# A change to a kernel

A Trainium2 kernel in Tile for eight cores. Each change is traced through the code before it is run; then its result is given, and at the end why.

## The inputs

From the reference program:

~~~python
D_MODEL = 1024
BATCH = 1
SEQ = 512
DEPTH = 2
GRID_W = 64
MEM_LEN = 256
HEAD_DIM = 64
NA_HEADS = 6
NA_WIDTH = NA_HEADS * HEAD_DIM
HY_WIDTH = 256
DIL_HEADS = 6
DIL_WIDTH = DIL_HEADS * HEAD_DIM
MIX_WIDTH = NA_WIDTH + HY_WIDTH + DIL_WIDTH
IN_COLS = 3 * MIX_WIDTH
NA_ROWS = 8
NA_COLS = 16
HY_SHORT = 3
HY_BANDS = 16
HY_EMB = 2 * HY_BANDS + 1
HY_FILTER_W = 64
HY_SHORT_DECAY_PCT = 0.3
HY_LONG_DECAY_PCT = 1.5
HY_TARGET = 1e-2
DIL_CONFIGS = ((128, 1), (512, 4), (2048, 16))
T5_BUCKETS = 32
T5_MAX_DIST = 1024
XA_HEADS = 4
XA_HEAD_DIM = D_MODEL // XA_HEADS
FFN_HIDDEN = 2816
RMS_EPS = 1e-6
NEG_INF = -1e30
FFN1_PRE, FFN1_POST, MIX_PRE, MIX_GROUP, MIX_POST, XA_PRE, XA_MEM, XA_POST, FFN2_PRE, FFN2_POST = range(10)
N_NORMS = 10
kernel_name = "hybrid_natten_hyena_dilated_encoder"
~~~

The reference program's inputs, by name, type and shape, before any split over the cores:

~~~text
x: bfloat16 [1, 512, 1024]
mem: bfloat16 [1, 256, 1024]
norm_g: bfloat16 [2, 10, 1024]
w_in: bfloat16 [2, 1024, 3072]
w_out: bfloat16 [2, 1024, 1024]
na_rpb: bfloat16 [2, 6, 15, 31]
t5_table: bfloat16 [32, 6]
hy_conv_w: bfloat16 [2, 3, 768]
hy_conv_b: bfloat16 [2, 768]
hy_f_w1: bfloat16 [2, 33, 64]
hy_f_b1: bfloat16 [2, 64]
hy_f_w2: bfloat16 [2, 64, 64]
hy_f_b2: bfloat16 [2, 64]
hy_f_w3: bfloat16 [2, 64, 64]
hy_f_b3: bfloat16 [2, 64]
hy_f_w4: bfloat16 [2, 64, 512]
hy_freq: bfloat16 [2, 64]
hy_decay: bfloat16 [2, 512]
hy_skip: bfloat16 [2, 256]
xa_wq: bfloat16 [2, 1024, 1024]
xa_wkv: bfloat16 [2, 1024, 2048]
xa_wo: bfloat16 [2, 1024, 1024]
ffn_w_in: bfloat16 [2, 2, 1024, 5632]
ffn_w_out: bfloat16 [2, 2, 2816, 1024]
~~~

## The kernel

This version passes the check below. Parts that the changes do not touch are left out, as marked.

~~~python
import math
import ml_dtypes
import numpy as np
import concourse.bass as bass
from concourse import mybir
F32 = mybir.dt.float32
BF = mybir.dt.bfloat16
AF = mybir.ActivationFunctionType
ALU = mybir.AluOpType
AX = mybir.AxisListType
GROUPS = [list(range(8))]
ALL = ("core_a", "core_b", "hbm")
NEG = -1e30
EPS = 1e-6
L = 512
def input_shard_spec():
    return {
        "x": (None, ALL, None),
        "ffn_w_out": (None, None, ALL, None),
    }
def _bf(a):
    return np.ascontiguousarray(np.asarray(a, np.float32).astype(ml_dtypes.bfloat16))
def _t5_bucket(rel):
    half, exact = 16, 8
    n = np.abs(rel)
    far = exact + (np.log(np.maximum(n, 1) / exact) / math.log(1024 / exact) * (half - exact)).astype(np.int32)
    far = np.minimum(far, half - 1)
    return (np.where(rel > 0, half, 0) + np.where(n < exact, n, far)).astype(np.int32)
def _constants():
# ... lines 30 to 39 left out
    C, S = np.cos(ang), np.sin(ang)
    def tiles(a):
        return a.reshape(4, 128, 512).transpose(1, 0, 2)
    c["dft"] = _bf(np.concatenate([tiles(C), tiles(S), tiles(C.T), tiles(S.T)], axis=1))
    tl = np.linspace(0.0, 1.0, L, dtype=np.float32)[:, None]
    bands = np.linspace(1e-4, 15, 16, dtype=np.float32)[None, :]
    a = np.float32(2.0 * math.pi / L) * np.arange(L, dtype=np.float32)[:, None] * bands
    z = np.concatenate([tl, np.cos(a), -np.sin(a)], axis=-1).astype(np.float32)
    c["zfeat"] = np.ascontiguousarray(z.T)
    c["tneg"] = np.ascontiguousarray(-tl[:, 0].reshape(4, 128).T)
    r = np.arange(15)[:, None]
    e = np.arange(128)[None, :]
# ... lines 52 to 66 left out
    m = np.concatenate([m[::-1], m[::-1]], axis=0)
    c["namask"] = _bf(np.stack([m if i < 6 else np.zeros_like(m) for i in range(8)]))
    return c
def kernel(tc, ins, outs):
# ... lines 71 to 74 left out
    ENG = mybir.EngineType
# ... lines 76 to 80 left out
    ):
        def ld(o, i):
            return nc.sync.dma_start(out=o, in_=i)
        def ldp(o, i):
            return nc.gpsimd.dma_start(out=o, in_=i)
        def mm(name="mm"):
            return pp.tile([128, 512], F32, name=name, tag="mm", bufs=5)
        def sm(name="sm"):
            return pp.tile([128, 512], F32, name=name, tag="sm", bufs=1)
        def tpt(shape, dt=BF):
            return pp.tile(shape, dt, name="tp", tag="tp", bufs=2)
        xb = [cp.tile([128, 256], BF, name="xb%d" % a) for a in range(2)]
        def load_x(a):
            xsrc = ins["x"][0]
            ld(xb[a][:], bass.AP(tensor=xsrc.tensor, offset=xsrc.offset + a * 32 * 1024, ap=[[256, 4], [1024, 32], [1, 256]]))
        ng = ins["norm_g"]
        gv = {}
        def load_g(l, *ns):
            for n in ns:
                t = sp.tile([128, 256], BF, name="gv", tag="gv", bufs=8)
                src = ng[l, n:n + 1, :]
                ld(t[:], bass.AP(tensor=src.tensor, offset=src.offset, ap=[[256, 4], [0, 32], [1, 256]]))
                gv[l, n] = t
        load_x(0)
        pair = cp.tile([128, 128], F32, name="pair")
# ... lines 106 to 108 left out
        idfl = cp.tile([128, 256], BF, name="idfl")
        ld(idfl[:], cst["idfl"][:, :])
        ident, flip = idfl[:, 0:128], idfl[:, 128:256]
        def load_wi(l, i, gate=False):
            wi = wp.tile([128, 8, 704], BF, name="wi", tag="wi", bufs=2)
            if gate:
                nc.vector.memset(wi[0:1, 0, 0:2], 0.0)
            wsrc = ins["ffn_w_in"][l, i].rearrange("(kt p) c -> p kt c", p=128)
            for part in range(2):
                for gu in range(2):
                    for h in range(2):
                        k0 = h * 4 + part * 2
                        ld(wi[:, k0:k0 + 2, gu * 352:(gu + 1) * 352],
                           wsrc[:, k0:k0 + 2, bass.ds(pid * 352 + gu * 2816, 352)])
            return wi
        def load_wo(l, i):
            wo = wp.tile([128, 3, 1024], BF, name="wo", tag="wo", bufs=2)
            src = ins["ffn_w_out"][l, i]
            for m, R in enumerate((128, 128, 96)):
                for c in range(2):
                    ld(wo[0:R, m, c * 512:(c + 1) * 512], src[m * 128:m * 128 + R, c * 512:(c + 1) * 512])
            return wo
        def load_ffn(l, i, gate=False):
            return load_wi(l, i, gate), load_wo(l, i)
        def load_mix(l):
            wm = wp.tile([128, 8, 480], BF, name="wm", tag="wm", bufs=1)
# ... lines 135 to 145 left out
        def load_sq(late, name, src):
            w = late.tile([128, 8, 1024], BF, name=name, tag=name, bufs=1)
            s = src.rearrange("(kt p) c -> p kt c", p=128)
            for k in range(8):
                for c in range(2):
                    ld(w[:, k, c * 512:(c + 1) * 512], s[:, k, c * 512:(c + 1) * 512])
            return w
        CC = {}
        def send(o, i, **kw):
            s = CC["sems"].pop(0)
            inc = CC["cc"].remote_dma_broadcast_einops(o, i, remote_sem=s, **kw)
            CC["cc"].wait_inc(s, inc, acquire=[o])
        def collective(outs_, n):
            CC["ctx"] = tc.collective(replica_groups=GROUPS, shared_outs=outs_, sems=n)
            CC["cc"] = CC["ctx"].__enter__()
            CC["sems"] = list(CC["cc"].sems)
        def end_collective():
            CC["ctx"].__exit__(None, None, None)
        evs = [[cp.tile([128, 8, 256], BF, name="ev%d%d" % (k, a)) for a in range(2)] for k in range(2)]
        recv = [cp.tile([128, 8, 256], BF, name="recv%d" % a) for a in range(2)]
        yrA = cp.tile([64, 8, 96], BF, name="yrA")
        yrB = cp.tile([64, 8, 64], BF, name="yrB")
        Mx = cp.tile([128, 8, 1024], BF, name="Mx")
        Vx = cp.tile([128, 8, 1024], BF, name="Vx")
        mhalf = cp.tile([128, 3], F32, name="mhalf")
        nc.vector.memset(mhalf[:], -0.5)
        X = [cp.tile([128, 256], F32, name="X%d" % a) for a in range(2)]
        res = [xb[0], xb[1]]
        def rpow(ss, dst_name="r"):
            st = pp.tile([128, 1], F32, name="st", tag="sm", bufs=1)
            nc.tensor.matmul(st[:], lhsT=pair[:], rhs=ss[:], start=True, stop=True)
            e = sp.tile([128, 1], F32, name="e")
            nc.vector.tensor_scalar(out=e[:], in0=st[:], scalar1=EPS, scalar2=None, op0=ALU.add)
            r = sp.tile([128, 1], F32, name="r")
            nc.gpsimd.tensor_tensor(out=r[:], in0=e[:], in1=mhalf[:, 0:1], op=ALU.pow)
            return r
        def post_steps(f, a, l, n, fscale, gscale, dst=None, fine=False):
            ss = sp.tile([128, 1], F32, name="ss")
            junk = sp.tile([128, 256], BF, name="junk")
            nc.scalar.activation(out=junk[:], in_=f[:, 0:256], func=AF.Square, scale=fscale / 32.0, accum_out=ss[:])
            fg = sp.tile([128, 256], F32, name="fg", tag="fg", bufs=2)
            nc.vector.scalar_tensor_tensor(out=fg[:], in0=f[:, 0:256], scalar=gscale, in1=gv[l, n][:], op0=ALU.mult, op1=ALU.mult)
            yield
            r = rpow(ss)
            if fine:
                yield
            d = X[a] if dst is None else dst
            nc.vector.scalar_tensor_tensor(out=d[:], in0=fg[:], scalar=r[:], in1=res[a][:], op0=ALU.mult, op1=ALU.add)
            res[a] = X[a]
        def pre_steps(a, l, n, box, fine=False):
            ss = sp.tile([128, 1], F32, name="ss")
            junk = sp.tile([128, 256], BF, name="junk")
            nc.vector.scalar_tensor_tensor(out=junk[:], in0=res[a][:], scalar=1.0 / 1024, in1=res[a][:], op0=ALU.mult, op1=ALU.mult, accum_out=ss[:])
            xg = sp.tile([128, 256], F32, name="xg", tag="fg", bufs=2)
            nc.vector.tensor_tensor(out=xg[:], in0=res[a][:], in1=gv[l, n][:], op=ALU.mult)
            yield
            r = rpow(ss)
            if fine:
                yield
            u = sp.tile([128, 256], BF, name="u", tag="u", bufs=2)
            nc.vector.tensor_scalar(out=u[:], in0=xg[:], scalar1=r[:], scalar2=None, op0=ALU.mult)
            yield
            box.append(transpose2(u, nc.vector.tensor_copy))
        def transpose2(u, copy):
            tp = tpt([128, 2, 128])
            for j in range(2):
                nc.tensor.transpose(tp[:, j, :], u[:, j * 128:(j + 1) * 128], ident)
            uT = sp.tile([128, 2, 128], BF, name="uT", tag="uT", bufs=3)
            copy(out=uT[:], in_=tp[:])
            return uT
        def pre_gather(a, l, n, ev, fine=False):
            box = []
            yield from pre_steps(a, l, n, box, fine)
            send(ev[a][:], box[0][:].rearrange("p a b -> p (a b)"), repeat="R p f -> S p R f")
        def evt(e, j, q):
            return e[:, :, j * 128 + q * 32:j * 128 + q * 32 + 32]
        def run(gen):
            for _ in gen or ():
                pass
        def merge(bulk, chain, at):
            for n, _ in enumerate(bulk):
                for _ in range(at.count(n)):
                    next(chain, None)
            run(chain)
        def both(*a, **k):
            run(both_steps(*a, **k))
        def both_steps(g0, g1, lag=0, rest_later=False):
            gens = [g0, g1]
            live = [True, True]
            for _ in range(lag):
                live[0] = live[0] and next(g0, "end") != "end"
                yield
            while live[0]:
                for k in range(2):
                    if live[k]:
                        live[k] = next(gens[k], "end") != "end"
                        yield
            if not rest_later:
                yield from g1
        ROWS = (128, 128, 96)
        def ffn_bulk(a, ev, wts, recv, hooks={}):
            def hook(k):
                for f in hooks.get((a, k), ()):
                    f()
            wi, wo = wts
            hT = sp.tile([128, 3, 2, 8, 16], BF, name="hT", tag="hT", bufs=2)
            for m in range(3):
                R = ROWS[m]
                acc = mm("acc")
                for gu in range(2):
                    c0 = gu * 352 + m * 128
                    n = 0
                    for j in range(2):
                        for q in range(4):
                            nc.tensor.matmul(acc[0:R, gu * 256:gu * 256 + 256], lhsT=wi[:, q * 2 + j, c0:c0 + R],
                                             rhs=evt(ev[a], j, q), start=(n == 0), stop=(n == 7))
                            n += 1
                    yield
                    if gu == 1:
                        th = sp.tile([128, 256], F32, name="th")
                        nc.scalar.activation(out=th[0:R, :], in_=acc[0:R, 0:256], func=AF.Tanh, scale=0.5)
                        aa = sp.tile([128, 256], F32, name="a")
                        nc.vector.scalar_tensor_tensor(out=aa[0:R, :], in0=th[0:R, :], scalar=1.0, in1=acc[0:R, 0:256], op0=ALU.add, op1=ALU.mult)
                        nc.vector.tensor_tensor(
                            out=hT[0:R, m].rearrange("p t s i -> p s t i"),
                            in0=aa[0:R, :].rearrange("p (s t i) -> p s t i", s=8, t=2),
                            in1=acc[0:R, 256:512].rearrange("p (s t i) -> p s t i", s=8, t=2), op=ALU.mult)
                    hook("g%d" % (m * 2 + gu))
                    if gu == 1:
                        yield
            part = sp.tile([128, 8, 256], BF, name="part%d" % a, tag="part%d" % a, bufs=1)
            pv = part[:].rearrange("p (q t) d -> p q t d", t=2)
            os = []
            def out_mm(n, ms):
                dh, tt = n // 2, n % 2
                for m in ms:
                    R = ROWS[m]
                    nc.tensor.matmul(os[n][:], lhsT=hT[0:R, m, tt].rearrange("p s i -> p (s i)"),
                                     rhs=wo[0:R, m, dh * 512:(dh + 1) * 512], start=(m == 0), stop=(m == 2))
            for n in range(3):
                os.append(mm("o"))
                out_mm(n, (0, 1))
            yield
            for n in range(4):
                dh, tt = n // 2, n % 2
                if n == 3:
                    os.append(mm("o"))
                out_mm(n, (2,) if n < 3 else (0, 1, 2))
                dst = pv[:, 2 * dh:2 * dh + 2, tt, :]
                ov = os[n][:].rearrange("p (q d) -> p q d", q=2)
                if tt == 0:
                    nc.scalar.copy(out=dst, in_=ov)
                else:
                    nc.vector.tensor_copy(out=dst, in_=ov)
                hook("o%d" % n)
                if tt == 1:
                    send(recv[a][dh * 64:(dh + 1) * 64], part[:, 4 * dh:4 * dh + 4, :], rearrange="R (S i) m d -> S (m i) R d")
                yield
            hook("end")
        def ffn_sum(a, l, npost, recv, dst=None):
            f = mm("f")
            for r8 in range(8):
                nc.tensor.matmul(f[:, 0:256], lhsT=ident, rhs=recv[a][:, r8, :], start=(r8 == 0), stop=(r8 == 7))
            yield from post_steps(f, a, l, npost, 0.5, 0.25, dst, fine=True)
        def ffn_chain(a, l, npost, recv, nl, npre, ev):
            yield from ffn_sum(a, l, npost, recv)
            yield from pre_gather(a, nl, npre, ev, fine=True)
        WA, WB = [], []
        msk = cp.tile([128, 64], BF, name="msk")
        P = {}
        def bias_loads(pr):
            na = pr.tile([90, 2, 128], BF, name="na_tab", bufs=1)
# ... lines 318 to 320 left out
            t5 = pr.tile([34, 6], BF, name="t5", bufs=1)
            nc.gpsimd.memset(t5[:], 1.0)
            ld(t5[0:32, :], ins["t5_table"][:, :])
            oh = pr.tile([34, 1920], BF, name="oh", tag="oh", bufs=1)
            ld(oh[:], cst["onehot"][:, :])
            ld(msk[:], cst["namask"][bass.ds(pid, 1)].rearrange("o p c -> (o p) c"))
            T = [nc.dram_tensor("bias_tab%d" % l, [12, 15, 128], BF) for l in range(2)]
            P.update(t5=t5, oh=oh, T=T, na=na, dt=pr.tile([6, 1920], BF, name="dil_tab", tag="dt", bufs=1))
        def bias_tab(q):
            o = sm("tab")
            nc.tensor.matmul(o[0:6, 0:480], lhsT=P["t5"][:], rhs=P["oh"][:, q * 480:(q + 1) * 480], start=True, stop=True)
            nc.vector.tensor_copy(out=P["dt"][:, q * 480:(q + 1) * 480], in_=o[0:6, 0:480])
        def bias_write():
            for l in range(2):
                ld(P["T"][l][0:6].rearrange("h r c -> (h r) c"), P["na"][:, l, :])
                ld(P["T"][l][6:12].rearrange("h r c -> h (r c)"), P["dt"][:])
        def bias_read():
            T = P["T"]
            for l in range(2):
                wa = cp.tile([128, 14, 64], BF, name="WA%d" % l)
# ... lines 341 to 344 left out
            wb = cp.tile([128, 10, 64], BF, name="WB")
# ... lines 346 to 350 left out
        BT = {}
        def bias_flip(l):
            t = WA[l]
            for c in range(2):
                o = pp.tile([128, 512], F32, name="flip", tag="tp", bufs=2)
                ov = o[:, 0:448].rearrange("p (a b) -> p a b", a=7)
                nc.tensor.matmul(ov, lhsT=flip, rhs=WA[l][:, c * 7:c * 7 + 7, :], start=True, stop=False)
                nc.tensor.matmul(ov, lhsT=flip, rhs=msk[:].unsqueeze(1).broadcast_to([128, 7, 64]), start=False, stop=True)
                nc.scalar.mul(out=t[:, c * 7:c * 7 + 7, :], in_=ov, mul=-1.0)
            BT["A", l] = t
        def bias_flip_b():
            t = WB[0]
            for c in range(2):
                o = pp.tile([128, 512], F32, name="flip", tag="tp", bufs=2)
                ov = o[:, 0:320].rearrange("p (a b) -> p a b", a=5)
                nc.tensor.matmul(ov, lhsT=flip, rhs=WB[0][:, c * 5:c * 5 + 5, :], start=True, stop=True)
                nc.scalar.mul(out=t[:, c * 5:c * 5 + 5, :], in_=ov, mul=-1.0)
            BT["B"] = t
        dft = cp.tile([128, 16, 512], BF, name="dft")
        cw = cp.tile([96, 2, 4], F32, name="cw")
        G1 = [cp.tile([128, 2, 4, 32], F32, name="G1_%d" % l) for l in range(2)]
        G2 = [cp.tile([128, 2, 4, 32], F32, name="G2_%d" % l) for l in range(2)]
        def dft_loads():
            for q in range(16):
                ld(dft[:, q, :], cst["dft"][:, q, :])
        def hy_loads(pr):
            zf = pr.tile([33, 512], F32, name="zf", bufs=1)
            ld(zf[:], cst["zfeat"][:, :])
            w1b = pr.tile([33, 2, 64], BF, name="w1b", bufs=1)
            ld(w1b[:], ins["hy_f_w1"].rearrange("l k n -> k l n"))
            bfv = pr.tile([128, 4], BF, name="bfv", bufs=1)
            for q, nm in enumerate(("hy_f_b1", "hy_f_b2", "hy_f_b3", "hy_freq")):
                ld(bfv[:, q:q + 1], ins[nm].rearrange("l (n o) -> (l n) o", o=1))
            P.update(h=zf, bfv=bfv, w1b=w1b)
        def hy_casts1(pr):
            fb = pr.tile([128, 4], F32, name="fb", bufs=1)
            nc.gpsimd.tensor_copy(out=fb[:], in_=P["bfv"][:])
            w1 = pr.tile([33, 128], F32, name="w1", bufs=1)
            nc.gpsimd.tensor_copy(out=w1[:], in_=P["w1b"][:].rearrange("k l n -> k (l n)"))
            P.update(fb=fb, w=[w1])
        def hy_loads2(pr):
            for nm in ("hy_f_w2", "hy_f_w3"):
                b = pr.tile([128, 128], BF, name=nm + "b", bufs=1)
# ... lines 394 to 397 left out
            w4b = pr.tile([128, 2, 2, 32], BF, name="w4b", bufs=1)
# ... lines 399 to 401 left out
            tneg = pr.tile([128, 4], F32, name="tneg", bufs=1)
            ldp(tneg[:], cst["tneg"][:, :])
            decb = pr.tile([128, 2, 2, 32], BF, name="decb", bufs=1)
            skb = pr.tile([128, 2, 32], BF, name="skb", bufs=1)
# ... lines 406 to 409 left out
            cwb = pr.tile([96, 2, 3], BF, name="cwb", bufs=1)
            cbb = pr.tile([96, 2], BF, name="cbb", bufs=1)
# ... lines 412 to 417 left out
        def hy_casts(pr):
            for nm in ("hy_f_w2", "hy_f_w3"):
                f = pr.tile([128, 128], F32, name=nm + "f", bufs=1)
                nc.gpsimd.tensor_copy(out=f[:], in_=P[nm][:])
                P["w"].append(f)
            w4 = pr.tile([128, 128], F32, name="w4", bufs=1)
            nc.gpsimd.tensor_copy(out=w4[:], in_=P["w4b"][:].rearrange("k a b c -> k (a b c)"))
            nc.gpsimd.tensor_copy(out=cw[:, :, 0:3], in_=P["cwb"][:])
            nc.gpsimd.tensor_copy(out=cw[:, :, 3:4], in_=P["cbb"][:].unsqueeze(2))
            sk = pr.tile([128, 2, 32], F32, name="sk", bufs=1)
            nc.gpsimd.tensor_scalar(out=sk[:], in0=P["skb"][:], scalar1=1.0 / 512, scalar2=None, op0=ALU.mult)
            P.update(w4=w4, sk=sk)
        def hy_decay(pr):
            absd = pr.tile([128, 128], F32, name="absd", bufs=1)
            dv = P["decb"][:].rearrange("p a b c -> p (a b c)")
            nc.vector.scalar_tensor_tensor(out=absd[:], in0=dv, scalar=-1.0, in1=dv, op0=ALU.mult, op1=ALU.max)
            E = pr.tile([128, 4, 128], F32, name="hyE", bufs=1)
            for tt in range(4):
                nc.scalar.activation(out=E[:, tt, :], in_=absd[:], func=AF.Exp, scale=P["tneg"][:, tt:tt + 1])
            P.update(E=E)
        def hy_mlp_a(pr, q):
            o = sm("mlp")
            nc.tensor.matmul(o[:], lhsT=P["w"][q][:], rhs=P["h"][:], start=True, stop=True)
            y = pr.tile([128, 512], F32, name="mlpy", tag="oh", bufs=1)
            nc.vector.tensor_scalar(out=y[:], in0=o[:], scalar1=P["fb"][:, q:q + 1], scalar2=P["fb"][:, 3:4], op0=ALU.add, op1=ALU.mult)
            k = pr.tile([128, 512], F32, name="mlpk", bufs=1)
            nc.vector.tensor_scalar(out=k[:], in0=y[:], scalar1=1.0 / (2 * math.pi), scalar2=12582912.0, op0=ALU.mult, op1=ALU.add)
            nc.vector.tensor_scalar(out=k[:], in0=k[:], scalar1=12582912.0, scalar2=None, op0=ALU.subtract)
            nc.vector.scalar_tensor_tensor(out=y[:], in0=k[:], scalar=-2 * math.pi, in1=y[:], op0=ALU.mult, op1=ALU.add)
            yc = pr.tile([128, 512], F32, name="mlpc", tag="hyhd", bufs=1)
            nc.vector.tensor_scalar(out=yc[:], in0=y[:], scalar1=math.pi, scalar2=-math.pi, op0=ALU.min, op1=ALU.max)
            P["y"] = yc
        def hy_mlp_b(pr):
            h = pr.tile([128, 512], F32, name="mlph", bufs=1)
            nc.scalar.activation(out=h[:], in_=P["y"][:], func=AF.Sin)
            P["h"] = h
        def hy_w4(pr):
            hd = pr.tile([128, 4, 2, 2, 32], F32, name="hyhd", tag="hyhd", bufs=1)
            hs = pr.tile([128, 2, 4, 64], BF, name="hyhs", bufs=1)
            o = mm("h4")
            for tt in range(4):
                nc.tensor.matmul(o[:, tt * 128:(tt + 1) * 128], lhsT=P["h"][:, tt * 128:(tt + 1) * 128], rhs=P["w4"][:], start=True, stop=True)
            nc.vector.tensor_tensor(out=hd[:].rearrange("p t a b c -> p (t a b c)"), in0=o[:], in1=P["E"][:].rearrange("p t c -> p (t c)"), op=ALU.mult)
            nc.vector.memset(hd[0:1, 0, :, 1, :], 0.0)
# ... lines 462 to 466 left out
        def hy_F():
            hs, sk = P["hs"], P["sk"]
            F = mm("Frs")
# ... lines 470 to 475 left out
            for l in range(2):
                fr = Fv[:, 0, :, l, :]
                fs = Fv[:, 1, :, l, :]
                for q in range(2):
                    nc.vector.scalar_tensor_tensor(out=G1[l][:, q], in0=fr, scalar=1.0 / 512, in1=sk[:, l, :].unsqueeze(1).broadcast_to([128, 4, 32]),
                                                   op0=ALU.mult, op1=ALU.add)
                    nc.scalar.mul(out=G2[l][:, q], in_=fs, mul=(-1.0 if q == 0 else 1.0) / 512)
        def mem_loads(pr):
            mb = pr.tile([128, 1024], BF, name="memb", bufs=1)
            src = ins["mem"][0]
            for c in range(2):
                ld(mb[:, c * 512:(c + 1) * 512], src[bass.ds((pid % 2) * 128, 128), c * 512:(c + 1) * 512])
            gm = []
            for l in range(2):
                g = pr.tile([128, 8], BF, name="gm%d" % l, bufs=1)
                ld(g[:], ng[l, 6].rearrange("(k p) -> p k", p=128))
                gm.append(g)
            P.update(mb=mb, gm=gm)
        def mem_norm(pr):
            mb = P["mb"]
            ms = pr.tile([128, 1], F32, name="memss", bufs=1)
            mn = pr.tile([128, 1024], BF, name="memn", tag="memn", bufs=1)
            nc.scalar.activation(out=mn[:], in_=mb[:], func=AF.Square, scale=1.0 / 32, accum_out=ms[:])
            nc.vector.tensor_scalar(out=ms[:], in0=ms[:], scalar1=EPS, scalar2=None, op0=ALU.add)
            mr = pr.tile([128, 1], F32, name="memr", bufs=1)
            nc.gpsimd.tensor_tensor(out=mr[:], in0=ms[:], in1=mhalf[:, 0:1], op=ALU.pow)
            nc.vector.tensor_scalar(out=mn[:], in0=mb[:], scalar1=mr[:], scalar2=None, op0=ALU.mult)
            P["mn"] = mn
            P["mT"] = pr.tile([128, 8, 128], BF, name="memT", bufs=1)
        def mem_T(k):
            tp = pp.tile([128, 4, 128], BF, name="memtp", tag="tp", bufs=2)
            for kk in range(4):
                nc.tensor.transpose(tp[:, kk, :], P["mn"][:, (k + kk) * 128:(k + kk + 1) * 128], ident)
            nc.vector.tensor_copy(out=P["mT"][:, k:k + 4, :], in_=tp[:])
        mg1 = cp.tile([128, 8, 128], BF, name="memg1")
        def mem_g(pr, l):
            mg = pr.tile([128, 8, 128], BF, name="memg0", tag="memn", bufs=1) if l == 0 else mg1
            nc.gpsimd.tensor_tensor(out=mg[:], in0=P["mT"][:], in1=P["gm"][l][:].unsqueeze(2).broadcast_to([128, 8, 128]), op=ALU.mult)
            P["mg%d" % l] = mg
        def xa_tiles():
            k0 = wp.tile([128, 8, 704], BF, name="kt0", tag="wi", bufs=2)[:].rearrange("p a b -> p (a b)")
            k1 = wp.tile([128, 3, 1024], BF, name="kt1", tag="wo", bufs=2)[:].rearrange("p a b -> p (a b)")
            v = lambda t: t.rearrange("p (k c) -> p k c", k=8)
            return dict(wk=v(k0[:, 0:2048]), wv=v(k0[:, 2048:4096]), wq=v(k1[:, 0:2048]), qt=[v(k0[:, 4096:5120]), v(k1[:, 2048:3072])])
        def xa_loads(l, V):
            for nm, src, off in (("wq", ins["xa_wq"], 0), ("wk", ins["xa_wkv"], 0), ("wv", ins["xa_wkv"], 1024)):
                w = src[l].rearrange("(kt p) c -> p kt c", p=128)
                for k in range(0, 8, 2):
                    ld(V[nm][:, k:k + 2, :], w[:, k:k + 2, bass.ds((pid // 2) * 256 + off, 256)])
        def xa_wo_load(l, late, V):
            w = late.tile([128, 2, 1024], BF, name="wov", tag="wov", bufs=1)
            for c in range(2):
                for h in range(2):
                    ld(w[:, c, h * 512:(h + 1) * 512], ins["xa_wo"][l][bass.ds((pid // 2) * 256 + c * 128, 128), h * 512:(h + 1) * 512])
            V["wo"] = w
        def xa_q(V):
            for c in range(2):
                tp = pp.tile([128, 8, 128], BF, name="qtp", tag="tp", bufs=2)
                for k in range(8):
                    nc.tensor.transpose(tp[:, k, :], V["wq"][:, k, c * 128:(c + 1) * 128], ident)
                (nc.scalar.copy if c == 0 else nc.vector.tensor_copy)(out=V["qt"][c], in_=tp[:])
                yield
        def xa_k(l, V):
            o = mm("kps")
            for w in range(2):
                for c in range(2):
                    for k in range(8):
                        nc.tensor.matmul(o[:, (w * 2 + c) * 128:(w * 2 + c + 1) * 128], lhsT=V["wv" if w else "wk"][:, k, c * 128:(c + 1) * 128],
                                         rhs=P["mg%d" % l][:, k, :], start=(k == 0), stop=(k == 7))
            kT = sp.tile([128, 2, 128], BF, name="xkT", bufs=1)
            nc.scalar.mul(out=kT[:], in_=o[:, 0:256].rearrange("p (c m) -> p c m", c=2), mul=1.0 / 16)
            vT = sp.tile([128, 2, 128], BF, name="xvT", bufs=1)
            nc.vector.tensor_copy(out=vT[:], in_=o[:, 256:512].rearrange("p (c m) -> p c m", c=2))
            V.update(kT=kT, vT=vT)
        def xa_m(V):
            V["M"] = sp.tile([128, 8, 256], BF, name="xM", tag="part0", bufs=1)[:].rearrange("p a b -> p (a b)")[:, 0:1024]
            for h in range(2):
                o = mm("mps")
                for k in range(4):
                    for c in range(2):
                        nc.tensor.matmul(o[:, k * 128:(k + 1) * 128], lhsT=V["qt"][c][:, h * 4 + k, :], rhs=V["kT"][:, c, :], start=(c == 0), stop=(c == 1))
                (nc.scalar.copy if h == 0 else nc.vector.tensor_copy)(out=V["M"][:, h * 512:(h + 1) * 512], in_=o[:])
        def xa_v(V):
            V["V"] = sp.tile([128, 8, 256], BF, name="xV", tag="part1", bufs=1)[:].rearrange("p a b -> p (a b)")[:, 0:1024]
            for h in range(2):
                o = mm("vps")
                for c in range(2):
                    nc.tensor.matmul(o[:], lhsT=V["vT"][:, c, :], rhs=V["wo"][:, c, h * 512:(h + 1) * 512], start=(c == 0), stop=(c == 1))
                (nc.scalar.copy if h == 0 else nc.vector.tensor_copy)(out=V["V"][:, h * 512:(h + 1) * 512], in_=o[:])
        def xa_send(V):
            send(Mx[:], V["M"], repeat="R p f -> S p R f")
            send(Vx[:], V["V"], repeat="R p f -> S p R f")
        def mix_tiles():
            t = {}
            for nm in ("kp", "qp", "vp", "hp"):
                t[nm] = mm(nm)
            return t
        def proj(a, ev, wm, T):
            for nm, c0, w in (("kp", 128, 128), ("qp", 0, 128), ("hp", 256, 96), ("vp", 352, 128)):
                n = 0
                dst = T[nm][0:w, :].rearrange("p (s a t) -> p s a t", s=8, a=2)[:, :, a, :]
                for j in range(2):
                    for q in range(4):
                        nc.tensor.matmul(dst, lhsT=wm[:, q * 2 + j, c0:c0 + w], rhs=evt(ev[a], j, q), start=(n == 0), stop=(n == 7))
                        n += 1
                yield
        def mix_core(l, T, hooks, yrA, yrB):
            def hook(k):
                for f in hooks.get(k, ()):
                    f()
            kp, qp, hp, vp = T["kp"], T["qp"], T["hp"], T["vp"]
            ysA = sp.tile([64, 8, 96], BF, name="ysA", bufs=1)
            ysB = sp.tile([64, 8, 64], BF, name="ysB", bufs=1)
            nc.gpsimd.memset(ysB[:], 0.0)
            va = sp.tile([128, 4, 2, 65], BF, name="va", bufs=1)
            nc.gpsimd.memset(va[:, :, :, 64:65], 1.0)
            kT = sp.tile([128, 512], BF, name="kT", bufs=1)
            qT = sp.tile([128, 512], BF, name="qT", bufs=1)
            vT = sp.tile([128, 512], BF, name="vT", tag="vx", bufs=1)
# ... lines 595 to 597 left out
            uc = sp.tile([128, 512], F32, name="uc", tag="uc", bufs=1)[0:96]
            H = {}
            def hy0():
                nc.vector.tensor_scalar(out=uc, in0=hp[0:96, :], scalar1=cw[:, l, 1:2], scalar2=cw[:, l, 3:4], op0=ALU.mult, op1=ALU.add)
                nc.vector.scalar_tensor_tensor(out=uc[:, 1:512], in0=hp[0:96, 0:511], scalar=cw[:, l, 0:1], in1=uc[:, 1:512], op0=ALU.mult, op1=ALU.add)
            def hy1():
                nc.vector.scalar_tensor_tensor(out=uc[:, 0:511], in0=hp[0:96, 1:512], scalar=cw[:, l, 2:3], in1=uc[:, 0:511], op0=ALU.mult, op1=ALU.add)
                z = sp.tile([64, 512], BF, name="z", bufs=1)
                nc.scalar.copy(out=z[32:64, :], in_=uc[64:96, :])
                nc.vector.tensor_tensor(out=z[0:32, :], in0=uc[32:64, :], in1=uc[0:32, :], op=ALU.mult)
                H["z"] = z
            def hy2():
                tz = pp.tile([128, 4, 64], BF, name="tz", tag="sm", bufs=1)
                for tt in range(4):
                    nc.tensor.transpose(tz[:, tt, :], H["z"][:, tt * 128:(tt + 1) * 128], ident[0:64, 0:64])
                zT = sp.tile([128, 4, 64], BF, name="zT", bufs=1)
                nc.vector.tensor_copy(out=zT[:], in_=tz[:])
                H["zT"] = zT
            def hy3():
                Z = pp.tile([128, 2, 4, 32], F32, name="Z", tag="sm", bufs=1)
# ... lines 618 to 621 left out
                T1 = sp.tile([128, 2, 4, 32], F32, name="T1", tag="th")
                T2 = sp.tile([128, 2, 4, 32], F32, name="T2", tag="a")
# ... lines 624 to 626 left out
                Y = sp.tile([128, 2, 4, 32], BF, name="Y", bufs=1)
                nc.vector.tensor_tensor(out=Y[:], in0=T1[:], in1=T2[:], op=ALU.add)
                H["Y"] = Y
            def hy4():
                yp = pp.tile([128, 4, 32], F32, name="yp", tag="sm", bufs=1)
                for tt in range(4):
                    for n in range(8):
                        nc.tensor.matmul(yp[:, tt, :], lhsT=dft[:, 8 + n, tt * 128:(tt + 1) * 128], rhs=H["Y"][:, n // 4, n % 4, :], start=(n == 0), stop=(n == 7))
                yv = ysA[:].rearrange("p (t h) c -> p t h c", h=2)
                for h in range(2):
                    b = h * 64
                    nc.vector.tensor_tensor(out=yv[:, :, h, 64:96], in0=yp[b:b + 64], in1=H["zT"][b:b + 64, :, 32:64], op=ALU.mult)
            U = {}
            def att_s(un):
                hd, qi = (0, un) if un < 4 else (1, un - 4)
                b = hd * 64
                S = mm("S")
                Wt = BT["A", l] if hd == 0 else BT["B"]
                w0 = (384 - 128 * qi) if hd == 0 else 128 * (1 - qi)
                nc.tensor.matmul(S[:], lhsT=qT[b:b + 64, qi * 128:(qi + 1) * 128], rhs=kT[b:b + 64, :], start=True, stop=True)
                nm = sp.tile([128, 1], F32, name="nm", bufs=3)
                nc.vector.tensor_tensor_reduce(out=S[:], in0=S[:], in1=Wt[:].rearrange("p a b -> p (a b)")[:, w0:w0 + 512], scale=1.0, scalar=3e38,
                                               op0=ALU.add, op1=ALU.min, accum_out=nm[:])
                Pb = sp.tile([128, 512], BF, name="P", tag="P", bufs=3)
                nc.scalar.activation(out=Pb[:], in_=S[:], func=AF.Exp, bias=nm[:], scale=-1.0)
                U[un] = Pb
            def att_t(un):
                tp = tpt([128, 4, 128])
                for kt in range(4):
                    nc.tensor.transpose(tp[:, kt, :], U[un][:, kt * 128:(kt + 1) * 128], ident)
                PT = sp.tile([128, 4, 128], BF, name="PT", tag="PT", bufs=2)
                if un % 2 == 0:
                    nc.scalar.copy(out=PT[:], in_=tp[:])
                else:
                    nc.vector.tensor_copy(out=PT[:], in_=tp[:])
                U[un] = PT
            def att_v(un):
                hd = 0 if un < 4 else 1
                if un % 2 == 0:
                    U["ot"] = mm("ot")
# ... lines 667 to 670 left out
                if un % 2 == 1:
                    rc = sp.tile([64, 4], F32, name="rc")
                    nc.vector.reciprocal(out=rc[:], in_=ov[:, :, 64])
                    s0 = (un // 2) * 4
                    dst = ysA[:, s0:s0 + 4, 0:64] if hd == 0 else ysB[:, bass.ds((pid % 2) * 4, 4), :]
                    nc.vector.tensor_tensor(out=dst, in0=ov[:, :, 0:64], in1=rc[:].unsqueeze(2).broadcast_to([64, 4, 64]), op=ALU.mult)
            def vprep():
                nc.scalar.copy(out=vT[:], in_=vp[:])
                tv = tpt([128, 4, 128])
                for kt in range(4):
                    nc.tensor.transpose(tv[:, kt, :], vT[:, kt * 128:(kt + 1) * 128], ident)
                nc.scalar.copy(out=va[:, :, :, 0:64], in_=tv[:].rearrange("p t (h c) -> p t h c", h=2))
# ... lines 683 to 714 left out
            hook("a2a")
        def group_norm(yrA, yrB, gg):
            s4 = sp.tile([64, 4], F32, name="s4")
            a384 = 1.0 / math.sqrt(384.0)
            srcs = [(yrA[:, 0:6, 0:64], a384), (yrA[:, :, 64:96], 1.0 / 16), (yrA[:, 6:8, 0:64], a384), (yrB[:], a384)]
            for q, (s, sc) in enumerate(srcs):
                junk = sp.tile([128, 512], BF, name="junkg", bufs=1)[0:64].rearrange("p (a b) -> p a b", a=8)
                jv = junk[:, 0:s.shape[1], 0:s.shape[2]]
                if q in (0, 3):
                    nc.scalar.activation(out=jv, in_=s, func=AF.Square, scale=sc, accum_out=s4[:, q:q + 1])
                else:
                    nc.vector.scalar_tensor_tensor(out=jv, in0=s, scalar=sc * sc, in1=s, op0=ALU.mult, op1=ALU.mult, accum_out=s4[:, q:q + 1])
            nc.vector.tensor_tensor(out=s4[:, 2:3], in0=s4[:, 2:3], in1=s4[:, 3:4], op=ALU.add)
            s3 = sp.tile([64, 3], F32, name="s3")
            nc.vector.tensor_scalar(out=s3[:], in0=s4[:, 0:3], scalar1=EPS, scalar2=None, op0=ALU.add)
            r3 = sp.tile([64, 3], F32, name="r3")
            nc.gpsimd.tensor_tensor(out=r3[:], in0=s3[:], in1=mhalf[0:64, :], op=ALU.pow)
            yn = sp.tile([64, 16, 64], BF, name="yn", tag="uc", bufs=1)
            nc.vector.tensor_scalar(out=yn[:, 0:6, :], in0=yrA[:, 0:6, 0:64], scalar1=r3[:, 0:1], scalar2=None, op0=ALU.mult)
            nc.scalar.activation(out=yn[:, 6:10, :].rearrange("p a b -> p (a b)").rearrange("p (r c) -> p r c", r=8), in_=yrA[:, :, 64:96], func=AF.Copy, scale=r3[:, 1:2])
            nc.vector.tensor_scalar(out=yn[:, 10:12, :], in0=yrA[:, 6:8, 0:64], scalar1=r3[:, 2:3], scalar2=None, op0=ALU.mult)
            ysel = yrB[:].rearrange("p (j e) f -> p j e f", e=2)[:, :, bass.ds(pid // 4, 1), :]
            nc.vector.tensor_scalar(out=yn[:, 12:16, :].unsqueeze(2), in0=ysel, scalar1=r3[:, 2:3], scalar2=None, op0=ALU.mult)
            tp = tpt([128, 8, 64])
            for k in range(8):
                nc.tensor.transpose(tp[:, k, :], yn[:, 2 * k:2 * k + 2, :].rearrange("p a b -> p (a b)"), ident[0:64, 0:64])
            yT = sp.tile([128, 8, 64], BF, name="yT", bufs=1)
            nc.vector.tensor_tensor(out=yT[:], in0=tp[:], in1=gg[:].unsqueeze(2).broadcast_to([128, 8, 64]), op=ALU.mult)
            return yT
        def sq_mm(lhs, rhs):
            f = mm("f")
            for k in range(8):
                for q in range(4):
                    nc.tensor.matmul(f[q * 32:(q + 1) * 32, 0:256], lhsT=lhs(k), rhs=rhs(k, q), start=(k == 0), stop=(k == 7),
                                     tile_position=(0, q * 32))
            return f
        def rows_lhs(uT):
            return lambda k: uT[:, k % 2, (k // 2) * 32:(k // 2) * 32 + 32]
        def tail(a, l, yT, wout, ev):
            f = sq_mm(lambda k: yT[:, k, a * 32:(a + 1) * 32], lambda k, q: wout[:, k, q * 256:(q + 1) * 256])
            yield from post_steps(f, a, l, 4, 1.0, 1.0)
            box = []
            yield from pre_steps(a, l, 5, box)
            yield
            S = sq_mm(rows_lhs(box[0]), lambda k, q: Mx[:, 2 * q:2 * q + 2, k * 128:(k + 1) * 128])
            nm = sp.tile([128, 1], F32, name="xnm")
            nc.vector.tensor_reduce(out=nm[:], in_=S[:, 0:256], axis=AX.X, op=ALU.max, negate=True)
            Pb = sp.tile([128, 256], BF, name="xP", tag="xr", bufs=2)
            den = sp.tile([128, 1], F32, name="xden")
            nc.scalar.activation(out=Pb[:], in_=S[:, 0:256], func=AF.Exp, bias=nm[:], accum_out=den[:])
            yield
            rd = sp.tile([128, 1], F32, name="xrd")
            nc.vector.reciprocal(out=rd[:], in_=den[:])
            Pn = sp.tile([128, 256], BF, name="xPn", tag="xr", bufs=2)
            nc.vector.tensor_scalar(out=Pn[:], in0=Pb[:], scalar1=rd[:], scalar2=None, op0=ALU.mult)
            yield
            PT = transpose2(Pn, nc.vector.tensor_copy)
            yield
            f = sq_mm(rows_lhs(PT), lambda k, q: Vx[:, k, q * 256:(q + 1) * 256])
            yield from post_steps(f, a, l, 7, 1.0, 1.0, fine=(a == 1))
            yield from pre_gather(a, l, 8, ev, fine=(a == 1))
        def load_gg(l):
            b = cp.tile([128, 8], BF, name="gg%d" % l)
            ld(b[:], ng[l, 3].rearrange("(k p) -> p k", p=128))
            return b
        MANUAL = {ENG.PE, ENG.DVE, ENG.Activation}
        def manual(more=set()):
            m = tc.manual_schedule(engines=MANUAL | more)
            m.__enter__()
            return m
        ms = manual({ENG.Pool})
        wi = load_wi(0, 0)
        prep_ctx = tc.sbuf_pool(name="prep", bufs=1)
        pr = prep_ctx.__enter__()
        wo = load_wo(0, 0)
        bias_loads(pr)
        hy_loads(pr)
        mem_loads(pr)
        load_g(0, 1, 2)
        W = {}
        gg = [load_gg(0), load_gg(1)]
        XV = [xa_tiles()]
        def loads_b():
            bias_write()
            W["wm"] = load_mix(0)
            bias_read()
            xa_loads(0, XV[0])
            dft_loads()
            load_g(0, 4, 5)
            W["f2"] = load_ffn(0, 1)
        F0 = {
            (0, "g3"): [lambda: hy_casts1(pr)],
            (0, "g4"): [lambda: bias_tab(0)],
            (0, "g5"): [lambda: bias_tab(1)],
            (0, "o1"): [lambda: bias_tab(2)],
            (0, "o2"): [lambda: bias_tab(3), loads_b],
            (0, "end"): [lambda: hy_mlp_a(pr, 0)],
            (1, "g3"): [lambda: hy_casts(pr)],
            (1, "g5"): [lambda: hy_decay(pr), lambda: hy_mlp_b(pr)],
            (1, "end"): [lambda: hy_mlp_a(pr, 1), lambda: hy_mlp_b(pr), lambda: mem_norm(pr)],
        }
        late_ctx = tc.sbuf_pool(name="late", bufs=1, reuse_waits="tile")
        def open_late():
            prep_ctx.__exit__(None, None, None)
            W["late"] = late_ctx.__enter__()
            W["wout"] = load_sq(W["late"], "wout", ins["w_out"][0])
            xa_wo_load(0, W["late"], XV[0])
            load_g(0, 7, 8)
        M0 = {
            "u0": [lambda: hy_w4(pr), hy_F],
            "u2": [lambda: xa_k(0, XV[0])],
            "u3": [open_late],
            "pv": [lambda: xa_m(XV[0]), lambda: xa_v(XV[0])],
            "a2a": [lambda: xa_send(XV[0])],
        }
        FF = [3, 4, 6, 7, 9, 10]
        FB = [0, 1, 3, 4, 6, 7]
        def ffn_out(a):
            ob = sp.tile([128, 256], BF, name="ob", tag="u", bufs=2)
            yield from ffn_sum(a, 1, 9, recv, ob)
            send(evs[0][a][:], ob[:], repeat="R p f -> S p R f")
            dst = out[0].rearrange("(r a t) d -> a t r d", r=8, a=2)[a]
            for q in range(4):
                nc.sync.dma_start(out=dst[:, :, q * 256:(q + 1) * 256], in_=evs[0][a][q * 32:(q + 1) * 32])
        def proj_q(a, ev, wm, T, V):
            yield from proj(a, ev, wm, T)
            yield from xa_q(V)
        def mix_all(l, ev, hooks):
            nonlocal ms
            T = mix_tiles()
            heat(8 if l == 1 else 5)
            merge(proj_q(0, ev, W["wm"], T, XV[l]), CH[1], [0, 1, 2, 3])
            for f in hooks.get("pre", ()):
                f()
            if l == 1:
                W["f2"] = load_ffn(1, 1, gate=True)
                load_g(1, 4, 5, 7)
                xa_k(1, XV[1])
                heat(4)
            run(proj(1, ev, W["wm"], T))
            ms.__exit__(None, None, None)
            def again():
                nonlocal ms
                ms = manual({ENG.Pool})
            mix_core(l, T, dict(hooks, manual=[again]), yrA, yrB)
            return group_norm(yrA, yrB, gg[l])
        def heat(n):
            wt = mm("wt")
            for _ in range(2 * n):
                nc.tensor.matmul(wt[:, 0:256], lhsT=xb[0][:, 0:128], rhs=xb[0][:], start=True, stop=True)
        CH = {}
        shared = [t[:] for t in evs[0] + evs[1] + recv + [yrA, yrB, Mx, Vx]]
        collective(shared, 38)
        def warm(n):
            wt = mm("wt")
            for _ in range(n):
                nc.tensor.matmul(wt[:, 0:256], lhsT=xb[0][:, 0:128], rhs=xb[0][:], start=True, stop=True)
                yield
        def start():
            yield from both_steps(pre_gather(0, 0, 0, evs[0]), pre_gather(1, 0, 0, evs[0]), lag=1)
        wg = warm(30)
        for _ in range(3):
            next(wg)
        for _ in start():
            for _ in range(3):
                next(wg, None)
        run(wg)
        hy_loads2(pr)
        run(ffn_bulk(0, evs[0], (wi, wo), recv, F0))
        merge(ffn_bulk(1, evs[0], (wi, wo), recv, F0), ffn_chain(0, 0, 1, recv, 0, 2, evs[1]), FF)
        CH[1] = ffn_chain(1, 0, 1, recv, 0, 2, evs[1])
        def exp_table():
            t = sp.tile([128, 1], F32, name="et")
            nc.scalar.activation(out=t[:], in_=mhalf[:, 0:1], func=AF.Exp)
        M0["pre"] = [lambda: mem_T(0), lambda: mem_T(4), lambda: mem_g(pr, 0), lambda: mem_g(pr, 1),
                     lambda: hy_mlp_a(pr, 2), lambda: bias_flip(0), bias_flip_b, lambda: hy_mlp_b(pr), exp_table]
        yT = mix_all(0, evs[1], M0)
        late = W["late"]
        W["wm"] = load_mix(1)
        load_g(0, 9)
        f10 = load_ffn(1, 0)
        tl = [tail(a, 0, yT, W["wout"], evs[0]) for a in range(2)]
        both(tl[0], tl[1], lag=2, rest_later=True)
        bias_flip(1)
        load_g(1, 0, 1, 2)
        W["wout"] = load_sq(late, "wout", ins["w_out"][1])
        heat(3)
        merge(ffn_bulk(0, evs[0], W["f2"], recv), tl[1], [0, 1, 3, 4])
        XV.append(xa_tiles())
        merge(ffn_bulk(1, evs[0], W["f2"], recv), ffn_chain(0, 0, 9, recv, 1, 0, evs[1]), FF)
        xa_loads(1, XV[1])
        xa_wo_load(1, late, XV[1])
        heat(3)
        merge(ffn_bulk(0, evs[1], f10, recv), ffn_chain(1, 0, 9, recv, 1, 0, evs[1]), FB)
        merge(ffn_bulk(1, evs[1], f10, recv), ffn_chain(0, 1, 1, recv, 1, 2, evs[0]), FF)
        CH[1] = ffn_chain(1, 1, 1, recv, 1, 2, evs[0])
        M1 = {"pv": [lambda: xa_m(XV[1]), lambda: xa_v(XV[1])], "a2a": [lambda: xa_send(XV[1])]}
        yT = mix_all(1, evs[0], M1)
        load_g(1, 8, 9)
        tl = [tail(a, 1, yT, W["wout"], evs[1]) for a in range(2)]
        both(tl[0], tl[1], lag=2, rest_later=True)
        heat(5)
        merge(ffn_bulk(0, evs[1], W["f2"], recv), tl[1], [0, 1, 3, 4])
        merge(ffn_bulk(1, evs[1], W["f2"], recv), ffn_out(0), [3, 4, 6])
        heat(6)
        run(ffn_out(1))
        end_collective()
        ms.__exit__(None, None, None)
        late_ctx.__exit__(None, None, None)
~~~

## The check

Each version is built for the chip and then run in the instruction-level simulator with its race detector on. The run must end, and the outputs must be finite and agree with the reference within bounds. A version can fail by a data race, a semaphore race, a deadlock, NaN or inf, wrong values, a read of memory that it has not written, or a refusal by the build. The simulator fills memory that was never written with NaN and refuses most reads of bytes that still belong to an earlier tile. Tile gives a tile its slot at its first write; tiles of one tag take their slots in the order in which the code first writes them, while other ready work may be reordered; a deadlock over slots is found when the kernel is built.

## Change 1, to the kernel above

~~~diff
--- before.py
+++ after.py
@@ -185,10 +185,10 @@
             nc.scalar.activation(out=junk[:], in_=f[:, 0:256], func=AF.Square, scale=fscale / 32.0, accum_out=ss[:])
             fg = sp.tile([128, 256], F32, name="fg", tag="fg", bufs=2)
             nc.vector.scalar_tensor_tensor(out=fg[:], in0=f[:, 0:256], scalar=gscale, in1=gv[l, n][:], op0=ALU.mult, op1=ALU.mult)
-            yield
+            yield 2.5
             r = rpow(ss)
             if fine:
-                yield
+                yield 1.2
             d = X[a] if dst is None else dst
             nc.vector.scalar_tensor_tensor(out=d[:], in0=fg[:], scalar=r[:], in1=res[a][:], op0=ALU.mult, op1=ALU.add)
             res[a] = X[a]
@@ -198,13 +198,13 @@
             nc.vector.scalar_tensor_tensor(out=junk[:], in0=res[a][:], scalar=1.0 / 1024, in1=res[a][:], op0=ALU.mult, op1=ALU.mult, accum_out=ss[:])
             xg = sp.tile([128, 256], F32, name="xg", tag="fg", bufs=2)
             nc.vector.tensor_tensor(out=xg[:], in0=res[a][:], in1=gv[l, n][:], op=ALU.mult)
-            yield
+            yield 1.2
             r = rpow(ss)
             if fine:
-                yield
+                yield 1.2
             u = sp.tile([128, 256], BF, name="u", tag="u", bufs=2)
             nc.vector.tensor_scalar(out=u[:], in0=xg[:], scalar1=r[:], scalar2=None, op0=ALU.mult)
-            yield
+            yield 0.45
             box.append(transpose2(u, nc.vector.tensor_copy))
         def transpose2(u, copy):
             tp = tpt([128, 2, 128])
@@ -242,6 +242,15 @@
                         yield
             if not rest_later:
                 yield from g1
+        def timed(g0, g1, lag):
+            left = [[0.0, 0, g0], [lag, 1, g1]]
+            while left:
+                q = min(left, key=lambda e: e[:2])
+                dt = next(q[2], None)
+                if dt is None:
+                    left.remove(q)
+                else:
+                    q[0] += dt
         ROWS = (128, 128, 96)
         def ffn_bulk(a, ev, wts, recv, hooks={}):
             def hook(k):
@@ -752,27 +761,27 @@
             return lambda k: uT[:, k % 2, (k // 2) * 32:(k // 2) * 32 + 32]
         def tail(a, l, yT, wout, ev):
             f = sq_mm(lambda k: yT[:, k, a * 32:(a + 1) * 32], lambda k, q: wout[:, k, q * 256:(q + 1) * 256])
-            yield from post_steps(f, a, l, 4, 1.0, 1.0)
+            yield from post_steps(f, a, l, 4, 1.0, 1.0, fine=True)
             box = []
-            yield from pre_steps(a, l, 5, box)
-            yield
+            yield from pre_steps(a, l, 5, box, fine=True)
+            yield 0.65
             S = sq_mm(rows_lhs(box[0]), lambda k, q: Mx[:, 2 * q:2 * q + 2, k * 128:(k + 1) * 128])
             nm = sp.tile([128, 1], F32, name="xnm")
             nc.vector.tensor_reduce(out=nm[:], in_=S[:, 0:256], axis=AX.X, op=ALU.max, negate=True)
             Pb = sp.tile([128, 256], BF, name="xP", tag="xr", bufs=2)
             den = sp.tile([128, 1], F32, name="xden")
             nc.scalar.activation(out=Pb[:], in_=S[:, 0:256], func=AF.Exp, bias=nm[:], accum_out=den[:])
-            yield
+            yield 2.9
             rd = sp.tile([128, 1], F32, name="xrd")
             nc.vector.reciprocal(out=rd[:], in_=den[:])
-            Pn = sp.tile([128, 256], BF, name="xPn", tag="xr", bufs=2)
+            Pn = sp.tile([128, 256], BF, name="xPn", tag="xn", bufs=2)
             nc.vector.tensor_scalar(out=Pn[:], in0=Pb[:], scalar1=rd[:], scalar2=None, op0=ALU.mult)
-            yield
+            yield 0.35
             PT = transpose2(Pn, nc.vector.tensor_copy)
-            yield
+            yield 0.65
             f = sq_mm(rows_lhs(PT), lambda k, q: Vx[:, k, q * 256:(q + 1) * 256])
-            yield from post_steps(f, a, l, 7, 1.0, 1.0, fine=(a == 1))
-            yield from pre_gather(a, l, 8, ev, fine=(a == 1))
+            yield from post_steps(f, a, l, 7, 1.0, 1.0, fine=True)
+            yield from pre_gather(a, l, 8, ev, fine=True)
         def load_gg(l):
             b = cp.tile([128, 8], BF, name="gg%d" % l)
             ld(b[:], ng[l, 3].rearrange("(k p) -> p k", p=128))
@@ -894,12 +903,12 @@
         load_g(0, 9)
         f10 = load_ffn(1, 0)
         tl = [tail(a, 0, yT, W["wout"], evs[0]) for a in range(2)]
-        both(tl[0], tl[1], lag=2, rest_later=True)
+        timed(tl[0], tl[1], 2.75)
         bias_flip(1)
         load_g(1, 0, 1, 2)
         W["wout"] = load_sq(late, "wout", ins["w_out"][1])
         heat(3)
-        merge(ffn_bulk(0, evs[0], W["f2"], recv), tl[1], [0, 1, 3, 4])
+        run(ffn_bulk(0, evs[0], W["f2"], recv))
         XV.append(xa_tiles())
         merge(ffn_bulk(1, evs[0], W["f2"], recv), ffn_chain(0, 0, 9, recv, 1, 0, evs[1]), FF)
         xa_loads(1, XV[1])
@@ -912,9 +921,9 @@
         yT = mix_all(1, evs[0], M1)
         load_g(1, 8, 9)
         tl = [tail(a, 1, yT, W["wout"], evs[1]) for a in range(2)]
-        both(tl[0], tl[1], lag=2, rest_later=True)
+        timed(tl[0], tl[1], 2.75)
         heat(5)
-        merge(ffn_bulk(0, evs[1], W["f2"], recv), tl[1], [0, 1, 3, 4])
+        run(ffn_bulk(0, evs[1], W["f2"], recv))
         merge(ffn_bulk(1, evs[1], W["f2"], recv), ffn_out(0), [3, 4, 6])
         heat(6)
         run(ffn_out(1))
~~~

### Trace

1. Hunks in order.
 - `post_steps`: bare yields become `yield 2.5` and `yield 1.2`. No buffers change.
 - `pre_steps`: yields become 1.2, 1.2 and 0.45.
 - New helper `timed(g0, g1, lag)`: a scheduler over two generators at build time.
 - `tail`: every yield gets a number, `fine=True` is passed everywhere, and `Pn` moves from tag "xr" to new tag "xn" (2 bufs of [128, 256] BF).
 - Both layers: `both(..., lag=2, rest_later=True)` becomes `timed(tl[0], tl[1], 2.75)`, and `merge(ffn_bulk(0, ...), tl[1], [0, 1, 3, 4])` becomes `run(ffn_bulk(0, ...))`. This touches the order of accesses to tags ss, e, r, fg, u, uT, xr, xn, sm, mm and tp, and the send order into `evs`.

2. Does `timed` mistake a yield for the end? `dt = next(q[2], None)` treats None as exhausted, so one bare yield would drop a chain early. The yields reached from `tail` are `post_steps` (2.5, 1.2), `pre_steps` (1.2, 1.2, 0.45), and its own 0.65, 2.9, 0.35 and 0.65. `pre_gather` delegates to `pre_steps` and adds none. All are numbers, so both chains run to the end, each with its send. `min(..., key=lambda e: e[:2])` compares time and index only, never a generator; `left.remove(q)` removes the exhausted entry.

3. Other consumers of the numbers: `both_steps` tests `!= "end"`, `merge` calls `next(chain, None)` and ignores the value, and `run` ignores it. The count of yields in `ffn_chain` is unchanged, since it already passed `fine=True`, so the positions in `FF` and `FB` still mean the same steps.

4. The schedule by hand. One chain's steps fall at 0 (f, ss, fg), 2.5 (r), 3.7 (d, ss, xg), 4.9 (r), 6.1 (u), 6.55 (uT), 7.2 (S, Pb, den), 10.1 (rd, Pn), 10.45 (PT), 11.1 (f, ss, fg), 13.6 (r), 14.8 (d, ss, xg), 16.0 (r), 17.2 (u), 17.65 (uT, send). Call these 0S0 to 0S14, and chain 1's, which are 2.75 later, 1S0 to 1S14. The emitted order is 0S0, 0S1, 1S0, 0S2, 0S3, 1S1, 0S4, 1S2, 0S5, 0S6, 1S3, 1S4, 1S5, 1S6, 0S7, 0S8, 0S9, 1S7, 1S8, 0S10, 1S9, 0S11, 0S12, 1S10, 0S13, 1S11, 0S14, 1S12, 1S13, 1S14.

5. Tag "fg", 2 bufs, is held longest. First writes are 0S0, 1S0, 0S2, 1S2, 0S9, 1S9, 0S11, 1S11. At 0S2 the `d` instruction reads chain 0's fg before xg is written, both on VectorE, so a slot is free. At 1S2 the same holds for chain 1. At 0S9, xg of chain 0 was consumed at 0S4. At most two are live, in strict alternation, so no cycle forms.

6. Tag "xr". Pb0 is written at 0S6 and Pb1 at 1S6, while Pb0 is read only at 0S7. Would Pn0 need a third slot? With the old tag it would: Pn0 would wait for a slot that Pn0 itself frees by reading Pb0. The new `tag="xn"` removes that: "xr" holds Pb0 and Pb1, and "xn" holds Pn0 (read at 0S8) and Pn1. The change is exactly the one the new order needs.

7. Small tiles with the pool's default bufs. The depth of `sp` lies in left-out lines. For "r": 0S3's r is live until 0S4, and 1S1 writes another between. Even with one slot, Pool would wait for `u` of 0S4 on VectorE, which does not need that later Pool write. "xden" is similar: Pb1's accumulator would at worst wait for rd0, which needs only ScalarE work already done.

8. "ss" is stricter. 1S0 writes ss and the TensorE read is at 1S1; between them 0S2 writes another, read at 0S3. With one slot, 0S2 would wait for the matmul of 1S1, behind 0S3's matmul on the in-order TensorE: a cycle. Two slots suffice: 0S0's tile is read at 0S1, and 0S3 precedes 1S2. The same pair recurs at 1S9 and 0S11. Does the passing code already hold two? Under lag 2 its ss lifetimes never overlap, so it does not settle the depth. Tags meant to be single state `bufs=1` in this pool (`kT`, `uc`, `ysA`), while `ss`, `e`, `r`, `th` state nothing, which suggests a default above one. That remains an inference.

9. Remaining slots. "u" has 2: u0 is written at 0S4 and read at 0S5, u1 at 1S4 and 1S5, no third live. "uT" has 3: each is read in its chain's next step, at most two live. "sm" has 1: `st` is written and read by `e` within one step, so the next matmul waits only on an earlier VectorE instruction. "tp" and "mm" tiles are likewise evacuated in their own step.

10. Sends. Each `send` pops one semaphore; the count is unchanged and all cores run the same order. Chain 1's send into `evs[0][1]` now comes before `ffn_bulk(0)`. Could a peer still be reading old bytes? Its last read was in layer 0's first FFN, and the mix exchange with data from every peer lies between. In layer 1, `evs[1][1]` was last read with `f10`, again before the mix. `ffn_bulk(0)` reads `ev[0]` and bulk 1 reads `ev[1]` after their `wait_inc(..., acquire=[o])`. `recv[0]` was last read before the mix too.

11. Does removing the merge lose work? `tl[1]` is exhausted by `timed`, so nothing of it is left. `res[1]` is X[1] before `ffn_chain(1, 0, 9, ...)` reads it. Loads now emitted after the tails, `load_g(1, 0, 1, 2)` and the new `wout`, replace tiles whose readers all come earlier: gv of (0, 0..2), and wout read only at 0S0 and 1S0.

12. Operands and space. `Pn` keeps its shape, dtype and engine. "xn" adds 2 × 512 bytes = 1 KiB per partition; the total cannot be formed because pool lines are left out.

13. Weighing. The riskiest new access is the Pb/Pn pair, closed by `tag="xn"`. The residual doubts are the unprinted depth of `sp` for "ss" and the 1 KiB of space. The forecast is a pass.

Verdict before the run: it passes the check (chance of passing: 86 in 100).

### Result

The version passed the check.

## Why change 1 passed

A near version deadlocked:

~~~text
concourse.bass_interp.DeadlockException: Deadlock detected!
Tile kt1_1791 (needed by I-1925, InstDMACopy from kernel.py::83) is waiting for a slot of tag 'wo' of pool 'wts' (bufs=2); all of that tag's slots are held by wo_1303, wo_468.
Tile gv_2350 (needed by I-2351, InstDMACopy from kernel.py::83) is waiting for a slot of tag 'gv' (without tag= or offset=, a tile's tag is its name) of pool 'work' (bufs=8); all of that tag's slots are held by gv_1141, gv_1143, gv_1292, gv_1668, gv_1670, gv_1672, gv_2346, gv_2348.
[cut]
~~~

From that version to this one:

~~~diff
--- before.py
+++ after.py
@@ -775,5 +775,5 @@
             rd = sp.tile([128, 1], F32, name="xrd")
             nc.vector.reciprocal(out=rd[:], in_=den[:])
-            Pn = sp.tile([128, 256], BF, name="xPn", tag="xr", bufs=2)
+            Pn = sp.tile([128, 256], BF, name="xPn", tag="xn", bufs=2)
             nc.vector.tensor_scalar(out=Pn[:], in0=Pb[:], scalar1=rd[:], scalar2=None, op0=ALU.mult)
             yield 0.35
~~~

The place most easily broken is the handover from `Pb` to `Pn` now that both tails run interleaved to their ends. With `timed(tl[0], tl[1], 2.75)`, the code writes chain 0's `Pb`, then chain 1's `Pb`, and only then chain 0's `Pn`. `Pn` is computed from `in0=Pb[:]`, so chain 0's `Pb` cannot be released before `Pn` is written.

In the near version `Pn` carried `tag="xr", bufs=2`. Both slots were then held by the two `Pb` tiles, and chain 0's `Pn` needed a third: it waited for a slot that its own instruction had to free. `tag="xn"` gives `Pn` its own two slots and cuts that cycle.

The one differing line fixes the cause. The printed message part does not name "xr"; it shows `kt1` waiting on tag 'wo' and `gv` on tag 'gv' with all eight slots held. Those are likely downstream: the tails stop, so the `load_g` tiles and the wo tiles read after that point are never released. The rule comes from the code and from Tile giving a slot at first write.

The former order hid this: under lag 2, chain 0's `Pn` was written before chain 1's `Pb`, so that `Pb` merely waited for the slot of chain 0's `Pb`.

On a chip. No chip run of this version is shown, and a pass in the simulator leaves that open.

The trace in hindsight. The forecast was right, and step 6 decided it: two `Pb` tiles live at once, `Pn` unable to share their slots. The schedule of step 4 recounts correctly.

Step 8 holds in "Under lag 2 its ss lifetimes never overlap": without `fine`, chain 0's first `pre_steps` ss is written in its second step and read in its third, before chain 1's first step writes an ss, and the later ones do not overlap either. So the former code did not settle the depth. By step 8's own cycle the new order needs two "ss" slots, and the pass shows that they are there. Only step 8 leaned on the unprinted pool depth, since step 7 argued that one slot would do; the result also settles the 1 KiB of space in step 12. Step 9 is inexact in saying that each "uT" tile is read in its chain's next step: the last one of each chain is read by the `send` of its own step, which leaves at most two live.

To carry over. When two generator chains are interleaved more closely, list for each shared tag the tiles live at every first write; a tile computed from another of the same tag needs a free slot beyond all those still unread.
